# A change to a kernel

A Trainium2 kernel in Tile for eight cores. Each change is traced through the code before it is run; then its result is given, and at the end why.

## The inputs

From the reference program:

~~~python
D_MODEL = 2048
BATCH = 1
SEQ = 256
DEPTH = 2
MLSTM_WIDTH = D_MODEL
MLSTM_HEADS = 4
MLSTM_HEAD_DIM = MLSTM_WIDTH // MLSTM_HEADS
CHUNK = 128
QK_CONV = 5
FGATE_BIAS_LO = 3.0
FGATE_BIAS_HI = 6.0
CONV_WIDTH = D_MODEL
CONV_KERNEL = 31
EPS = 1e-6
_SIZES = (MLSTM_WIDTH,) * 5 + (4 * MLSTM_HEADS,) + (CONV_WIDTH,) * 3 + (D_MODEL,) * 2
N_IN = int(sum(_SIZES))
_OFFSETS = tuple(int(o) for o in np.cumsum(_SIZES)[:-1])
GATE_OFFSET = 5 * MLSTM_WIDTH
kernel_name = "bidir_mlstm_conformer_conv_gated_hybrid"
_drawn_inputs = setup_float32
def setup_float32(seed: int = 0) -> dict:
    key = jax.random.key(0)
    ks = jax.random.split(key, 16)
    f32 = jnp.float32
    L, D, H = DEPTH, D_MODEL, MLSTM_HEADS
    nrm = lambda k, shape, scale: scale * jax.random.normal(k, shape, f32)
    x = nrm(ks[0], (BATCH, SEQ, D), 1.0)
    norm_w = 1.0 + nrm(ks[1], (L, D), 0.02)
    w_in = nrm(ks[2], (L, D, N_IN), D ** -0.5)
    b_in = nrm(ks[3], (L, N_IN), 0.02)
    f_bias = jnp.linspace(FGATE_BIAS_LO, FGATE_BIAS_HI, H, dtype=f32)
    b_in = b_in.at[:, GATE_OFFSET + H:GATE_OFFSET + 2 * H].add(f_bias)
    b_in = b_in.at[:, GATE_OFFSET + 3 * H:GATE_OFFSET + 4 * H].add(f_bias)
    qk_conv_w = nrm(ks[4], (L, QK_CONV, 2 * MLSTM_WIDTH), QK_CONV ** -0.5)
    mlstm_norm_w = 1.0 + nrm(ks[5], (L, MLSTM_WIDTH), 0.02)
    w_a = nrm(ks[6], (L, MLSTM_WIDTH, D), MLSTM_WIDTH ** -0.5)
    dw_w = nrm(ks[7], (L, CONV_KERNEL, CONV_WIDTH), CONV_KERNEL ** -0.5)
    dw_b = nrm(ks[8], (L, CONV_WIDTH), 0.02)
    ln_w = 1.0 + nrm(ks[9], (L, CONV_WIDTH), 0.02)
    ln_b = nrm(ks[10], (L, CONV_WIDTH), 0.02)
    w_b = nrm(ks[11], (L, CONV_WIDTH, D), CONV_WIDTH ** -0.5)
    w_out = nrm(ks[12], (L, D, D), D ** -0.5)
    final_norm_w = 1.0 + nrm(ks[13], (D,), 0.02)
    return {"x": x, "norm_w": norm_w, "w_in": w_in, "b_in": b_in,
            "qk_conv_w": qk_conv_w, "mlstm_norm_w": mlstm_norm_w, "w_a": w_a,
            "dw_w": dw_w, "dw_b": dw_b, "ln_w": ln_w, "ln_b": ln_b, "w_b": w_b,
            "w_out": w_out, "final_norm_w": final_norm_w}
def setup_float32(seed=0):
    import zlib
    import numpy as np
    out = dict(_drawn_inputs(seed))
    spreads = {}
    factors = {'norm_w': 3.038,
     'mlstm_norm_w': 6.278,
     'dw_b': 5.337,
     'ln_w': 8.0,
     'ln_b': 8.0,
     'final_norm_w': 2.778}
    for name, (base, spread) in spreads.items():
        noise = np.random.default_rng([zlib.crc32(name.encode()), seed]).standard_normal(out[name].shape)
        drawn = base * np.exp(spread * noise) if base else spread * noise
        out[name] = __import__('jax').numpy.asarray(drawn.astype(out[name].dtype))
    for name, factor in factors.items():
        out[name] = (out[name] * factor).astype(out[name].dtype)
    return out
def setup_inputs():
    return {k: jnp.asarray(v).astype(jnp.bfloat16) for k, v in setup_float32(0).items()}
~~~

## The kernel

This version passes the check below. Parts that the changes do not touch are left out, as marked.

~~~python
import concourse.bass as bass
from concourse import mybir
from concourse.libnrt import (
    PhysicalAddress,
    get_dma_mask_from_physical,
    logical_to_physical_core_id,
)
BF = mybir.dt.bfloat16
F32 = mybir.dt.float32
AF = mybir.ActivationFunctionType
OP = mybir.AluOpType
AX = mybir.AxisListType
POOL = mybir.EngineType.Pool
L, S, D, KT = 2, 256, 2048, 16
HD = 512
EPS = 1e-6
GATE = 5 * D
NW = 6
PT, HT = 20, 10
ORDER_ONLY = mybir.DependencyInfo(mybir.DependencyClass.NoSync, mybir.DependencyReason.DATA)
SYNC = mybir.DependencyInfo(mybir.DependencyClass.Sync, mybir.DependencyReason.DATA)
N8 = ("core_a", "core_b", "hbm")
GROUPS = [list(range(8))]
R_NW, R_B, R_QK, R_MW, R_DW, R_DB, R_LW, R_LB, R_FW = 0, 2, 22, 42, 44, 106, 108, 110, 112
NROW = 114
Q, K, V, O, ZA, GA_, GB_, ZB, MGA, MGB = range(10)
def sec_off(s):
    return s * D if s < 5 else 5 * D + 16 + (s - 5) * D
def input_shard_spec():
    return {
        "w_a": (None, None, N8), "w_b": (None, None, N8), "w_out": (None, None, N8),
        "mlstm_norm_w": (None, N8), "dw_w": (None, None, N8), "dw_b": (None, N8),
        "ln_w": (None, N8), "ln_b": (None, N8), "final_norm_w": (N8,),
    }
def kernel(tc, ins, outs):
    nc = tc.nc
    out = outs[0][0]
    act, vec, pe, pool = nc.scalar, nc.vector, nc.tensor, nc.gpsimd
    from contextlib import ExitStack
    with ExitStack() as st:
        cp = st.enter_context(tc.sbuf_pool(name="c", bufs=1))
        wp = st.enter_context(tc.sbuf_pool(name="w", bufs=1))
        gp = st.enter_context(tc.sbuf_pool(name="g", bufs=1))
        sp = st.enter_context(tc.sbuf_pool(name="s", bufs=1))
        pacc = st.enter_context(tc.psum_pool(name="pacc", bufs=5))
        psm = st.enter_context(tc.psum_pool(name="psm", bufs=3))
        FR = mybir.dt.float32r
        warm = cp.tile([128, 1], F32, name="warm")
        vec.memset(warm[:], 0.0)
        act.activation(warm[:], warm[:], AF.Tanh)
        onesb = cp.tile([128, 128], BF, name="onesb")
        vec.memset(onesb[:], 1.0)
        ident = cp.tile([128, 128], BF, name="ident")
        pool.affine_select(out=ident[:], in_=onesb[:], pattern=[[-1, 128]], compare_op=OP.is_equal, fill=0.0, base=0, channel_multiplier=1)
        x = ins["x"][0]
        xt = [[sp.tile([128, D // 2], BF, name=f"xt{h}{t}") for t in range(2)] for h in range(2)]
        def load_x(h):
            for t, eng in ((0, nc.sync), (1, nc.sync if h else nc.scalar)):
                eng.dma_start(out=xt[h][t][:], in_=x[t * 128:(t + 1) * 128, h * (D // 2):(h + 1) * (D // 2)])
        load_x(0)
        nw0r = cp.tile([16, 128], BF, name="nw0r")
        nc.scalar.dma_start(out=nw0r[:], in_=ins["norm_w"][0].rearrange("(r c) -> r c", c=128))
        xo = cp.tile([128, 2, 256], BF, name="xo")
        prow = [cp.tile([NROW, 128], BF, name=f"prow{l}") for l in range(L)]
        vbr = [cp.tile([1, 272], BF, name=f"vbr{l}") for l in range(L)]
# ... lines 66 to 91 left out
        ORDER = (GB_, GA_, Q, V, K, O, ZB, ZA, MGB, MGA, "w_b", "w_a", "w_out")
        W = [{}, {}]
        LOADS = [(l, s, h) for l in range(L) for s in ORDER for h in range(2)]
        li = [0]
        def load_half(l, s, h, after=None):
            if s not in W[l]:
                W[l][s] = wp.tile([128, KT, 272], BF, name="w", bufs=NW)
# ... lines 99 to 107 left out
            if after is not None:
                for d in ld:
                    tc.add_manual_dep(d.ins, after.ins.name, SYNC, reason="load order")
        def load_w(after=None, halves=2):
            for _ in range(halves):
                if li[0] >= len(LOADS):
                    return
                load_half(*LOADS[li[0]], after)
                li[0] += 1
# ... lines 117 to 122 left out
        for _ in range(4):
            load_w()
        load_params(1, nc.sync, nc.sync, nc.sync, lambda: pid_s, nc.sync, lambda: pid_s)
        fwr = cp.tile([1, 256], BF, name="fwr")
        nc.sync.dma_start(out=fwr[:], in_=ins["final_norm_w"].rearrange("(o c) -> o c", o=1))
        identf = cp.tile([128, 128], F32, name="identf")
        up = cp.tile([128, 128], F32, name="up")
        lo = cp.tile([128, 128], F32, name="lo")
        onesf = cp.tile([128, 128], F32, name="onesf")
        onesr = cp.tile([128, 128], FR, name="onesr")
        mask = cp.tile([128, 2, 2, 256], BF, name="mask")
        mhalf = cp.tile([128, 2], F32, name="mhalf")
        eps8 = cp.tile([128, 8], F32, name="eps8")
        vec.memset(eps8[:], EPS / 8)
        lgz = cp.tile([128, 4], F32, name="lgz")
        vec.memset(lgz[:], 0.0)
        vec.memset(mhalf[:], -0.5)
        vec.memset(onesf[:], 1.0)
        vec.tensor_copy(onesr[:], onesf[:])
        vec.tensor_copy(identf[:], ident[:])
        def late_constants():
            vec.memset(mask[:], 0.0)
            pool.affine_select(out=up[:], in_=onesf[:], pattern=[[1, 128]], compare_op=OP.is_ge, fill=0.0, base=0, channel_multiplier=-1)
            pool.affine_select(out=lo[:], in_=onesf[:], pattern=[[-1, 128]], compare_op=OP.is_ge, fill=0.0, base=0, channel_multiplier=1)
            for t in range(2):
                pool.affine_select(out=mask[:, 0, t, :], in_=mask[:, 0, t, :], pattern=[[-1, 256]], compare_op=OP.is_ge, fill=-1e30, base=128 * t, channel_multiplier=1)
                pool.affine_select(out=mask[:, 1, t, :], in_=mask[:, 1, t, :], pattern=[[1, 256]], compare_op=OP.is_ge, fill=-1e30, base=-128 * t, channel_multiplier=-1)
        def pairbuf(name):
            return [gp.tile([128, 8, 256], BF, name=f"{name}{j}") for j in range(2)]
        gxs = [gp.tile([128, 8, 2], F32, name=f"gxs{l}") for l in range(L)]
        gcs = [gp.tile([128, 8, 4], F32, name=f"gcs{l}") for l in range(L)]
        psx = [gp.tile([128, 2, 256], BF, name=f"psx{l}") for l in range(L)]
        hsx = [gp.tile([128, 2], F32, name=f"hsx{l}") for l in range(L)]
        gya, gc, gm = pairbuf("gya"), pairbuf("gc"), pairbuf("gm")
        gxj = [pairbuf("gx"), gya]
        shared = [t[:] for t in gxj[0] + gxs + gcs + psx + hsx + gya + gc + gm]
        par, parh, parq, vbb, dgc = [], [], [], [], []
        def make_params(l):
            pt = psm.tile([128, NROW], BF, name="small")
            pe.transpose(pt[:], prow[l][:], ident[0:NROW, 0:NROW])
            p = cp.tile([128, NROW], F32, name=f"par{l}")
            ph = cp.tile([128, NROW], F32, name=f"parh{l}")
            pq = cp.tile([128, NROW], F32, name=f"parq{l}")
            vec.tensor_copy(p[:], pt[:])
            vec.tensor_scalar(ph[:], p[:], 0.5, None, op0=OP.mult)
            vec.tensor_scalar(pq[:], p[:], 0.25, None, op0=OP.mult)
            pv = psm.tile([128, 272], F32, name="small")
            pe.matmul(pv[:], lhsT=onesb[0:1, :], rhs=vbr[l][:], start=True, stop=True)
            vb = cp.tile([128, 272], F32, name=f"vbb{l}")
            vec.tensor_copy(vb[:], pv[:])
            par.append(p)
            parh.append(ph)
            parq.append(pq)
            vbb.append(vb)
        def make_diag(l):
            dd = []
            for j in range(2):
                for a, b_ in ((0, HT), (HT, PT)):
                    d = cp.tile([128, HT, 128], BF, name=f"dgc{j}{a}")
                    n = b_ - a
                    pool.affine_select(out=d[:, 0:n, :],
                                       in_=par[l][:, R_DW + j + 2 * a:R_DW + j + 2 * b_ - 1:2].unsqueeze(2).broadcast_to([128, n, 128]),
                                       pattern=[[0, n], [-1, 128]], compare_op=OP.is_equal, fill=0.0, base=0, channel_multiplier=1)
                    dd.append(d)
            dgc.append(dd)
        def col(t, r, j=0):
            return t[:, r + j:r + j + 1]
        bcast_i = [None]
        def bcast(cols, n, name, exact=False):
            dt_ = F32 if exact else FR
            dg = sp.tile([128, n, 128], dt_, name="dg" + name)
            vec.tensor_tensor(dg[:], identf[:].unsqueeze(1).broadcast_to([128, n, 128]),
                              cols.unsqueeze(2).broadcast_to([128, n, 128]), op=OP.mult)
            ps = psm.tile([128, n * 128], F32, name="small")
            bcast_i[0] = pe.matmul(ps[:], lhsT=(onesf if exact else onesr)[:], rhs=dg[:].rearrange("p a b -> p (a b)"), start=True, stop=True)
            return ps
        hnj = [cp.tile([128, 8, 256], BF, name=f"hn{j}") for j in range(2)]
        nwp = psm.tile([128, 16], BF, name="small")
        pe.transpose(nwp[:], nw0r[:], ident[0:16, 0:16])
        nw0 = cp.tile([128, 16], F32, name="nw0")
        vec.tensor_copy(nw0[:], nwp[:])
        rs4 = cp.tile([128, 2, 2], F32, name="rs4")
        rs0 = cp.tile([128, 2], F32, name="rs0")
        x_i = []
        def x_in(k):
            h, kk = k // 8, k % 8
            tp = psm.tile([128, 256], BF, name="small")
            for t in range(2):
                tp_i = pe.transpose(tp[:, t * 128:(t + 1) * 128], xt[h][t][:, kk * 128:(kk + 1) * 128], ident[:])
            dst = hnj[k % 2][:, k // 2, :]
            x_i.append(vec.tensor_scalar(dst, tp[:], nw0[:, k:k + 1], None, op0=OP.mult))
            return tp_i
        for k in range(8):
            tp_i = x_in(k)
        for h in range(2):
            for t in range(2):
                junk = sp.tile([128, D // 2], BF, name="junk", bufs=2)
                act.activation(junk[:], xt[h][t][:], AF.Square, accum_out=rs4[:, h, t:t + 1])
        cpadv = [cp.tile([128, 286], BF, name=f"cpad{j}") for j in range(2)]
        qkpad = [cp.tile([128, 260], BF, name=f"qkpad{i}") for i in range(4)]
        xres = cp.tile([128, 2, 256], F32, name="xres")
        def rstd_bcast(rr):
            prb = bcast(rr, 2, "r")
            rb = sp.tile([128, 256], F32, name="rb")
            vec.tensor_copy(rb[:], prb[:])
            return rb
        def rstd_of(sums):
            rr = sp.tile([128, 2], F32, name="rr")
            if sums is rs0:
                vec.tensor_scalar(rr[:], sums[:], 1.0 / D, EPS, op0=OP.mult, op1=OP.add)
            else:
                rj = sp.tile([128, 2, 8], F32, name="rj")
                for t in range(2):
                    vec.scalar_tensor_tensor(rj[:, t, :], sums[:, :, t], 1.0 / D, eps8[:], op0=OP.mult, op1=OP.add, accum_out=rr[:, t:t + 1])
            pool.tensor_tensor(rr[:], rr[:], mhalf[:, 0:2], op=OP.pow)
            return rr
        def init_rest():
            for j in range(2):
                tp = psm.tile([128, 256], BF, name="small")
                for t in range(2):
                    pe.transpose(tp[:, t * 128:(t + 1) * 128], xo[:, t, j * 128:(j + 1) * 128], ident[:])
                vec.tensor_copy(xres[:, j, :], tp[:])
            for j in range(2):
                vec.memset(cpadv[j][:], 0.0)
            for i in range(4):
                vec.memset(qkpad[i][:], 0.0)
            late_constants()
        with tc.collective(replica_groups=GROUPS, shared_outs=shared, sems=26) as cc:
            sem_i = [0]
            def bc(dst, src, pat="R p f -> S p R f"):
                s = cc.sems[sem_i[0]]
                sem_i[0] += 1
                inc = cc.remote_dma_broadcast_einops(dst, src, remote_sem=s, repeat=pat)
                cc.wait_inc(s, inc, acquire=[dst])
            def pair(dst, src):
                s = cc.sems[sem_i[0]]
                sem_i[0] += 1
                n = None
                for arm in tc.SwitchCoreId([POOL], n=128):
                    peer = logical_to_physical_core_id(arm.logical ^ 1, arm.node_id_4)
                    pa = PhysicalAddress.from_phys(peer)
                    mask_ = get_dma_mask_from_physical(arm.pa.phys, peer)
                    assert n is None or n == mask_.bit_count()
                    n = mask_.bit_count()
                    cc.remote_dma(dst, src, remote_sem=s, pid=pa.pnc, routing_id=pa.rid, dma_engine_mask=mask_)
                cc.wait_inc(s, n, acquire=[dst])
            for l in range(L):
                if l == 0:
                    xraw = hnj
                    korder = list(range(KT))
                else:
                    xraw = gxj[l - 1]
                    korder = list(range(0, KT, 2)) + list(range(1, KT, 2))
                xk = lambda k: xraw[k % 2][:, k // 2, :]
                def follow(later, *earlier):
                    for e in earlier:
                        tc.add_manual_dep(later.ins, e.ins.name, ORDER_ONLY, reason="issue order")
                def mm(ps, w, j, ks, src, first, last, behind=()):
                    for i, k in enumerate(ks):
                        m = pe.matmul(ps, lhsT=w[:, k, j * 128:(j + 1) * 128], rhs=src(k),
                                      start=(first and i == 0), stop=(last and i == len(ks) - 1))
                        if i == 0:
                            follow(m, *behind)
                    return m
                tail = []
                def proj(s, *behind, load=True):
                    ps = pacc.tile([128, 2, 256], F32, name="acc")
                    for j in range(2):
                        b = list(behind[j]) if j < len(behind) else []
                        m = mm(ps[:, j, :], W[l][s], j, korder, xk, True, True, tail + b)
                        tail[:] = [m]
                    if load:
                        load_w()
                    return ps
                accs = {}
                order4 = [(GB_, 0), (GB_, 1), (GA_, 0), (GA_, 1)]
                for sj in order4:
                    accs[sj] = pacc.tile([128, 256], F32, name="acc")
                for h in range(2):
# ... lines 302 to 309 left out
                    if h == 0:
                        if l == 0:
                            tc.add_manual_dep(vec.tensor_tensor(rs0[:], rs4[:, 0, :], rs4[:, 1, :], op=OP.add).ins, x_i[-1].ins.name,
# ... lines 313 to 325 left out
                P, PH, PQ = par[l], parh[l], parq[l]
                rb2 = rb[:].unsqueeze(1).broadcast_to([128, 2, 256])
                def scaled(ps, *behind):
                    t = sp.tile([128, 2, 256], F32, name="usc", bufs=2)
                    follow(vec.tensor_tensor(t[:], ps[:], rb2, op=OP.mult), *behind)
                    return t
                def biased(dst, u, s, scale=1.0, func=AF.Identity, pb=None, behind=()):
                    pb = pb if pb is not None else P
                    for j in range(2):
                        a_ = act.activation(dst[:, j, :], u[:, j, :], func, bias=col(pb, R_B + 2 * s, j), scale=scale)
                        follow(a_, *behind)
                cb = sp.tile([128, 2, 256], BF, name="cb")
                for j in range(2):
                    ub = sp.tile([128, 256], F32, name="ub", bufs=2)
                    ua = sp.tile([128, 256], F32, name="ua", bufs=2)
# ... lines 341 to 345 left out
                qk = [sp.tile([128, 256], BF, name=f"qk{i}") for i in range(4)]
                def short_conv(si, s):
# ... lines 348 to 351 left out
                    for j in range(2):
                        i = si * 2 + j
                        a = sp.tile([128, 256], F32, name="qacc", bufs=2)
# ... lines 355 to 361 left out
                        tq = sp.tile([128, 256], F32, name="tq", bufs=2)
# ... lines 363 to 365 left out
                vt = sp.tile([128, 2, 256], BF, name="vt")
                gt = sp.tile([128, 2, 4], F32, name="gt")
                for t in range(2):
                    pv = pacc.tile([128, 272], F32, name="acc")
# ... lines 370 to 374 left out
                    vg = sp.tile([128, 16], F32, name="vg", bufs=2)
# ... lines 376 to 379 left out
                lg = sp.tile([128, 2, 2], F32, name="lg")
                fv = gt[:].rearrange("p t (d g) -> p d t g", g=2)
                iv, ff = fv[:, :, :, 0], fv[:, :, :, 1]
                ab = sp.tile([128, 2, 2], F32, name="ab")
# ... lines 384 to 388 left out
                pg = psm.tile([128, 4], F32, name="small")
# ... lines 390 to 392 left out
                gcum = sp.tile([128, 4], F32, name="gcum")
                vec.tensor_copy(gcum[:], pg[:])
                aa = sp.tile([128, 4], F32, name="aa")
# ... lines 396 to 398 left out
                am = sp.tile([128, 4, 256], F32, name="am")
                mx = sp.tile([128, 4], F32, name="mx")
                em = sp.tile([128, 4], F32, name="em")
# ... lines 402 to 407 left out
                wt = sp.tile([128, 4, 256], F32, name="wt")
# ... lines 409 to 412 left out
                for j in range(2):
                    ca = None
                    for tap in range(PT, 31):
                        pr = sp.tile([128, 256], F32, name="cprod", bufs=11) if ca is not None else sp.tile([128, 256], F32, name=f"cacc{j}")
# ... lines 417 to 425 left out
                sco = sp.tile([128, 2, 256], BF, name="sco")
                for t in range(2):
                    ps = psm.tile([128, 256], F32, name="small")
                    for j in range(2):
                        pe.matmul(ps[:], lhsT=qk[j][:, t * 128:(t + 1) * 128], rhs=qk[2 + j][:], start=(j == 0), stop=(j == 1))
                    sco_i = act.activation(sco[:, t, :], ps[:], AF.Copy, scale=0.25 * HD ** -0.5)
                pair(psx[l][:], sco[:])
                csq = sp.tile([128, 2, 256], BF, name="csq")
                for j in range(2):
                    pc = pacc.tile([128, 256], F32, name="acc")
                    for tap in range(PT):
                        pe.matmul(pc[:], lhsT=dgc[l][2 * j + tap // HT][:, tap % HT, :], rhs=cpadv[j][:, tap:tap + 256], start=(tap == 0), stop=(tap == PT - 1))
                    vec.tensor_tensor(cb[:, j, :], pc[:], cacc[j][:], op=OP.add)
                    act.activation(csq[:, j, :], cb[:, j, :], AF.Square)
                pst = psm.tile([128, 4], F32, name="small")
                for qi, srcb in enumerate((cb, csq)):
                    for t in range(2):
                        for j in range(2):
                            pe.matmul(pst[:, qi * 2 + t:qi * 2 + t + 1], lhsT=srcb[:, j, t * 128:(t + 1) * 128], rhs=onesb[:, 0:1], start=(j == 0), stop=(j == 1))
                cst = sp.tile([128, 4], F32, name="cst")
                cst_i = vec.tensor_copy(cst[:], pst[:])
                bc(gcs[l][:], cst[:])
                if l == 0:
                    make_params(1)
                    pfw = psm.tile([128, 256], F32, name="small")
                    pe.matmul(pfw[:], lhsT=onesb[0:1, :], rhs=fwr[:], start=True, stop=True)
                    fwb = cp.tile([128, 256], F32, name="fwb")
                    act.activation(fwb[:], pfw[:], AF.Copy, scale=0.5)
                u = scaled(proj(O, load=False))
                load_w(nmx_i)
                load_w()
                load_w()
                to = sp.tile([128, 2, 256], F32, name="to")
                biased(to, u, O, 0.5, AF.Tanh, PH)
                lst = sp.tile([128, 4], F32, name="lst")
                vec.tensor_reduce(lst[:], gcs[l][:].rearrange("p r c -> p c r"), axis=AX.X, op=OP.add)
                vec.tensor_scalar(lst[:], lst[:], 1.0 / D, None, op0=OP.mult)
                mu, m2 = lst[:, 0:2], lst[:, 2:4]
                ls2 = sp.tile([128, 4], F32, name="ls2")
                vec.tensor_tensor(ls2[:, 0:2], mu, mu, op=OP.mult)
                vec.tensor_tensor(ls2[:, 0:2], m2, ls2[:, 0:2], op=OP.subtract)
                lsa_i = vec.tensor_scalar(ls2[:, 0:2], ls2[:, 0:2], 0.0, EPS, op0=OP.max, op1=OP.add)
                pool.tensor_tensor(ls2[:, 0:2], ls2[:, 0:2], mhalf[:, 0:2], op=OP.pow)
                ssum = sp.tile([128, 2, 256], F32, name="ssum")
                follow(vec.tensor_tensor(ssum[:], sco[:], psx[l][:], op=OP.add), nmx_i)
                den = sp.tile([128, 4], F32, name="den")
                for d in range(2):
                    for t in range(2):
                        i = 2 * d + t
                        w_i = vec.scalar_tensor_tensor(wt[:, i, :], ssum[:, t, :], 1.0, wt[:, i, :], op0=OP.mult, op1=OP.mult, accum_out=den[:, i:i + 1])
                        if i == 0:
                            follow(w_i, lsa_i)
                vec.scalar_tensor_tensor(den[:], den[:], -1.0, den[:], op0=OP.mult, op1=OP.max)
                vec.tensor_tensor(den[:], den[:], em[:], op=OP.max)
                vec.reciprocal(den[:], den[:])
                pt = sp.tile([128, 2, 256], BF, name="pt")
                for t in range(2):
                    vec.tensor_scalar(wt[:, 2 + t, :], wt[:, 2 + t, :], den[:, 2 + t:3 + t], None, op0=OP.mult)
                    pt_i = vec.scalar_tensor_tensor(pt[:, t, :], wt[:, t, :], den[:, t:t + 1], wt[:, 2 + t, :], op0=OP.mult, op1=OP.add)
                ptp = psm.tile([128, 2, 256], BF, name="small")
                for t in range(2):
                    for sb in range(2):
                        ptp_i = pe.transpose(ptp[:, sb, t * 128:(t + 1) * 128], pt[:, t, sb * 128:(sb + 1) * 128], ident[:])
                pT = sp.tile([128, 2, 256], BF, name="pT")
                pT_i = act.activation(pT[:], ptp[:], AF.Copy)
                ph_ = psm.tile([128, 2, 256], F32, name="small")
                for j in range(2):
                    for sb in range(2):
                        ph_i = pe.matmul(ph_[:, j, :], lhsT=vt[:, sb, j * 128:(j + 1) * 128], rhs=pT[:, sb, :], start=(sb == 0), stop=(sb == 1))
                ht = sp.tile([128, 2, 256], F32, name="ht")
                ht_i = vec.scalar_tensor_tensor(ht[:], to[:], 1.0, ph_[:], op0=OP.add, op1=OP.mult)
                ls_i = vec.scalar_tensor_tensor(ls2[:, 2:4], mu, -1.0, ls2[:, 0:2], op0=OP.mult, op1=OP.mult)
                follow(ls_i, pt_i)
                plb = bcast(ls2[:], 4, "l")
                plb_i = bcast_i[0]
                cn = sp.tile([128, 2, 256], F32, name="xt10")
                vec.tensor_tensor(cn[:], cb[:], plb[:, 0:256].unsqueeze(1).broadcast_to([128, 2, 256]), op=OP.mult)
                vec.tensor_tensor(cn[:], cn[:], plb[:, 256:512].unsqueeze(1).broadcast_to([128, 2, 256]), op=OP.add)
                u = scaled(proj(ZB, load=False), pt_i)
                zb = sp.tile([128, 2, 256], F32, name="zb")
                tzb = sp.tile([128, 2, 256], F32, name="xt01")
                biased(zb, u, ZB, 0.25, AF.Identity, PQ, [pT_i])
                biased(tzb, u, ZB, 0.5, AF.Tanh, PH)
                vec.scalar_tensor_tensor(zb[:], tzb[:], 1.0, zb[:], op0=OP.add, op1=OP.mult)
                hsq = sp.tile([128, 2, 256], BF, name="hsq")
                hsq_i = act.activation(hsq[:], ht[:], AF.Square)
                pst = psm.tile([128, 2], F32, name="small")
                for t in range(2):
                    for j in range(2):
                        hst_i = pe.matmul(pst[:, t:t + 1], lhsT=hsq[:, j, t * 128:(t + 1) * 128], rhs=onesb[:, 0:1], start=(j == 0), stop=(j == 1))
                hst = sp.tile([128, 2], F32, name="hst")
                hstc_i = vec.tensor_copy(hst[:], pst[:])
                pair(hsx[l][:], hst[:])
                cv = sp.tile([128, 2, 256], F32, name="xt11")
                tcv = sp.tile([128, 2, 256], F32, name="junk", bufs=2)
                cf = sp.tile([128, 2, 256], BF, name="cf")
                for j in range(2):
                    act.activation(cv[:, j, :], cn[:, j, :], AF.Identity, bias=col(P, R_LB, j), scale=col(P, R_LW, j))
                    act.activation(tcv[:, j, :], cn[:, j, :], AF.Tanh, bias=col(PH, R_LB, j), scale=col(PH, R_LW, j))
                    vec.scalar_tensor_tensor(cv[:, j, :], tcv[:, j, :], 1.0, cv[:, j, :], op0=OP.add, op1=OP.mult)
                    vec.tensor_tensor(cf[:, j, :], cv[:, j, :], zb[:, j, :], op=OP.mult)
                    bc(gc[j][:], cf[:, j, :])
                u = scaled(proj(ZA, [], [ptp_i], load=False), pt_i, ls_i, ht_i)
                load_w(hstc_i)
                za = sp.tile([128, 2, 256], F32, name="za")
                tz = sp.tile([128, 2, 256], F32, name="xt00")
                biased(za, u, ZA, 0.5, AF.Identity, PH, [hsq_i])
                biased(tz, u, ZA, 0.5, AF.Tanh, PH)
                for j in range(2):
                    vec.tensor_scalar(za[:, j, :], za[:, j, :], col(P, R_MW, j), None, op0=OP.mult)
                    vec.scalar_tensor_tensor(za[:, j, :], tz[:, j, :], 1.0, za[:, j, :], op0=OP.add, op1=OP.mult)
                u = scaled(proj(MGB, [ph_i, plb_i], [hst_i], load=False), hstc_i)
                mgb = sp.tile([128, 2, 256], F32, name="mgb")
                biased(mgb, u, MGB, 0.5, AF.Tanh, PH)
                hr = sp.tile([128, 2], F32, name="hr")
                vec.tensor_tensor(hr[:], hst[:], hsx[l][:], op=OP.add)
                vec.tensor_scalar(hr[:], hr[:], 1.0 / HD, 4 * EPS, op0=OP.mult, op1=OP.add)
                pool.tensor_tensor(hr[:], hr[:], mhalf[:, 0:2], op=OP.pow)
                phb = bcast(hr[:], 2, "h")
                phb_i = bcast_i[0]
                vec.tensor_tensor(ht[:], ht[:], za[:], op=OP.mult)
                ya = sp.tile([128, 2, 256], BF, name="ya")
                for j in range(2):
                    ya_i = vec.tensor_tensor(ya[:, j, :], ht[:, j, :], phb[:], op=OP.mult)
                    bc(gya[j][:], ya[:, j, :])
                if l == 0:
                    make_diag(1)
                load_w(ya_i, halves=3)
                u = scaled(proj(MGA, load=False))
                mga = sp.tile([128, 2, 256], F32, name="mga")
                biased(mga, u, MGA, 0.5, AF.Tanh, PH)
                jk = list(range(0, KT, 2)) + list(range(1, KT, 2))
                mg = sp.tile([128, 2, 256], BF, name="mg")
                psa, psb = [], []
                for j in range(2):
                    psb.append(pacc.tile([128, 256], F32, name="acc"))
                    last = mm(psb[j][:], W[l]["w_b"], j, jk, lambda k: gc[k % 2][:, k // 2, :], True, True, tail + ([phb_i] if j else []))
                    tail[:] = [last]
                    vec.scalar_tensor_tensor(mgb[:, j, :], mgb[:, j, :], 1.0, psb[j][:], op0=OP.add, op1=OP.mult)
                for j in range(2):
                    psa.append(pacc.tile([128, 256], F32, name="acc"))
                    last = mm(psa[j][:], W[l]["w_a"], j, jk, lambda k: gya[k % 2][:, k // 2, :], True, True, tail)
                    tail[:] = [last]
                    vec.scalar_tensor_tensor(mga[:, j, :], mga[:, j, :], 1.0, psa[j][:], op0=OP.add, op1=OP.mult)
                    vec.tensor_tensor(mg[:, j, :], mga[:, j, :], mgb[:, j, :], op=OP.add)
                    bc(gm[j][:], mg[:, j, :])
                pso = [pacc.tile([128, 256], F32, name="acc") for _ in range(2)]
                gmk = lambda k: gm[k % 2][:, k // 2, :]
                if l + 1 < L:
                    first_h = []
                    for h in range(2):
                        for j in range(2):
                            m = mm(pso[j][:], W[l]["w_out"], j, jk[8 * h:8 * h + 8], gmk, h == 0, h == 1)
                            first_h.append(m)
                    load_w(first_h[0], halves=1)
                    xw = sp.tile([128, 2, 256], BF, name="xw")
                    xnw = sp.tile([128, 2, 256], F32, name="xt00")
                    for j in range(2):
                        vec.tensor_scalar(xnw[:, j, :], xres[:, j, :], col(par[l + 1], R_NW, j), None, op0=OP.mult)
                    xsq = sp.tile([128, 2, 256], BF, name="xsq")
                    for j in range(2):
                        vec.scalar_tensor_tensor(xw[:, j, :], pso[j][:], col(parh[l + 1], R_NW, j), xnw[:, j, :], op0=OP.mult, op1=OP.add)
                        bc(gxj[l][j][:], xw[:, j, :])
                        vec.scalar_tensor_tensor(xres[:, j, :], pso[j][:], 0.5, xres[:, j, :], op0=OP.mult, op1=OP.add)
                    for j in range(2):
                        act.activation(xsq[:, j, :], xres[:, j, :], AF.Square)
                    pst = psm.tile([128, 2], F32, name="small")
                    for t in range(2):
                        for j in range(2):
                            pe.matmul(pst[:, t:t + 1], lhsT=xsq[:, j, t * 128:(t + 1) * 128], rhs=onesb[:, 0:1], start=(j == 0), stop=(j == 1))
                    xst = sp.tile([128, 2], F32, name="xst")
                    vec.tensor_copy(xst[:], pst[:])
                    bc(gxs[l][:], xst[:])
                    xhi = cp.tile([128, 2, 256], BF, name="xhi")
                    xlo = cp.tile([128, 2, 256], BF, name="xlo")
                    vec.tensor_copy(xhi[:], xres[:])
                    vec.tensor_tensor(xlo[:], xres[:], xhi[:], op=OP.subtract)
                    ident2 = cp.tile([128, 384], BF, name="ident2")
                    vec.memset(ident2[:], 0.0)
                    vec.tensor_scalar(ident2[:, 128:256], ident[:], 2.0, None, op0=OP.mult)
                else:
                    xst = sp.tile([128, 2], F32, name="xst")
                    xf = sp.tile([128, 2, 256], BF, name="xf")
                    xsq = sp.tile([128, 2, 256], BF, name="xsq")
                    for t in range(2):
                        ts_ = slice(t * 128, (t + 1) * 128)
                        for i, src in enumerate((xhi, xlo)):
                            for j in range(2):
                                pe.matmul(pso[t][:], lhsT=src[:, j, ts_], rhs=ident2[:, 128 - 128 * j:384 - 128 * j], start=(i == 0 and j == 0), stop=False)
                    for h in range(2):
                        for t in range(2):
                            ts_ = slice(t * 128, (t + 1) * 128)
                            for i, k in enumerate(jk[8 * h:8 * h + 8]):
                                pe.matmul(pso[t][:], lhsT=gmk(k)[:, ts_], rhs=W[l]["w_out"][:, k, 0:256], start=False, stop=(h == 1 and i == 7))
                    for t in range(2):
                        vec.tensor_tensor(xf[:, t, :], pso[t][:], fwb[:], op=OP.mult)
                        act.activation(xsq[:, t, :], pso[t][:], AF.Square, scale=0.5, accum_out=xst[:, t:t + 1])
                    bc(gxj[l][0][:], xf[:, 0, :])
                    bc(gxs[l][:], xst[:])
                    bc(gxj[l][1][:], xf[:, 1, :])
                    rr = rstd_of(gxs[l])
                    for t in range(2):
                        g = gxj[l][t]
                        for hh in range(2):
                            r0 = 4 * hh
                            act.activation(g[:, r0 + 3:r0 + 4, :], g[:, r0 + 3:r0 + 4, :], AF.Copy, scale=rr[:, t:t + 1])
                            vec.tensor_scalar(g[:, r0:r0 + 3, :], g[:, r0:r0 + 3, :], rr[:, t:t + 1], None, op0=OP.mult)
                            nc.sync.dma_start(out=out[t * 128:(t + 1) * 128, r0 * 256:(r0 + 4) * 256], in_=g[:, r0:r0 + 4, :].rearrange("p r c -> p (r c)"))
~~~

## The check

Each version is built for the chip and then run in the instruction-level simulator with its race detector on. The run must end, and the outputs must be finite and agree with the reference within bounds. A version can fail by a data race, a semaphore race, a deadlock, NaN or inf, wrong values, a read of memory that it has not written, or a refusal by the build. The simulator fills memory that was never written with NaN and refuses most reads of bytes that still belong to an earlier tile. Tile gives a tile its slot at its first write; tiles of one tag take their slots in the order in which the code first writes them, while other ready work may be reordered; a deadlock over slots is found when the kernel is built. The race detector takes semaphore waits and drains, with what follows from them, as order. Queue order serves between TensorE's matmuls and transposes, except in the row-tile case below; on another engine it does not order a compute instruction's write after an earlier compute instruction's read, whatever the distance. It also counts as data races, when nothing orders them, two engines on one PSUM bank and 32-partition quadrant, reads included; two matmuls from different row tiles of one tiling mode into one bank and quadrant; and two Pool instructions in which different Q7 cores both read or both write the same 16 partitions, the cores being counted from each operand's start partition. A wait on an engine's compute instruction covers its earlier compute instructions. Most reads of SBUF or PSUM bytes last written under another tensor's name are refused, padding included.

## Change 1, to the kernel above

~~~diff
--- before.py
+++ after.py
@@ -23,6 +23,7 @@
 GROUPS = [list(range(8))]
 R_NW, R_B, R_QK, R_MW, R_DW, R_DB, R_LW, R_LB, R_FW = 0, 2, 22, 42, 44, 106, 108, 110, 112
 NROW = 114
+ALL, T0, T1 = slice(0, 256), slice(0, 128), slice(128, 256)
 Q, K, V, O, ZA, GA_, GB_, ZB, MGA, MGB = range(10)
 def sec_off(s):
     return s * D if s < 5 else 5 * D + 16 + (s - 5) * D
@@ -149,13 +150,14 @@
                 pool.affine_select(out=mask[:, 1, t, :], in_=mask[:, 1, t, :], pattern=[[1, 256]], compare_op=OP.is_ge, fill=-1e30, base=-128 * t, channel_multiplier=-1)
         def pairbuf(name):
             return [gp.tile([128, 8, 256], BF, name=f"{name}{j}") for j in range(2)]
-        gxs = [gp.tile([128, 8, 2], F32, name=f"gxs{l}") for l in range(L)]
+        gxs = [gp.tile([128, 8, 2 - l], F32, name=f"gxs{l}") for l in range(L)]
+        gxs2 = gp.tile([128, 8, 1], F32, name="gxs2")
         gcs = [gp.tile([128, 8, 4], F32, name=f"gcs{l}") for l in range(L)]
         psx = [gp.tile([128, 2, 256], BF, name=f"psx{l}") for l in range(L)]
         hsx = [gp.tile([128, 2], F32, name=f"hsx{l}") for l in range(L)]
         gya, gc, gm = pairbuf("gya"), pairbuf("gc"), pairbuf("gm")
-        gxj = [pairbuf("gx"), gya]
-        shared = [t[:] for t in gxj[0] + gxs + gcs + psx + hsx + gya + gc + gm]
+        gxj = [pairbuf("gx")] * 2
+        shared = [t[:] for t in gxj[0] + gxs + [gxs2] + gcs + psx + hsx + gya + gc + gm]
         par, parh, parq, vbb, dgc = [], [], [], [], []
         def make_params(l):
             pt = psm.tile([128, NROW], BF, name="small")
@@ -247,7 +249,7 @@
             for i in range(4):
                 vec.memset(qkpad[i][:], 0.0)
             late_constants()
-        with tc.collective(replica_groups=GROUPS, shared_outs=shared, sems=26) as cc:
+        with tc.collective(replica_groups=GROUPS, shared_outs=shared, sems=28) as cc:
             sem_i = [0]
             def bc(dst, src, pat="R p f -> S p R f"):
                 s = cc.sems[sem_i[0]]
@@ -452,9 +454,6 @@
                     fwb = cp.tile([128, 256], F32, name="fwb")
                     act.activation(fwb[:], pfw[:], AF.Copy, scale=0.5)
                 u = scaled(proj(O, load=False))
-                load_w(nmx_i)
-                load_w()
-                load_w()
                 to = sp.tile([128, 2, 256], F32, name="to")
                 biased(to, u, O, 0.5, AF.Tanh, PH)
                 lst = sp.tile([128, 4], F32, name="lst")
@@ -467,7 +466,11 @@
                 lsa_i = vec.tensor_scalar(ls2[:, 0:2], ls2[:, 0:2], 0.0, EPS, op0=OP.max, op1=OP.add)
                 pool.tensor_tensor(ls2[:, 0:2], ls2[:, 0:2], mhalf[:, 0:2], op=OP.pow)
                 ssum = sp.tile([128, 2, 256], F32, name="ssum")
-                follow(vec.tensor_tensor(ssum[:], sco[:], psx[l][:], op=OP.add), nmx_i)
+                ssum_i = vec.tensor_tensor(ssum[:], sco[:], psx[l][:], op=OP.add)
+                follow(ssum_i, nmx_i)
+                load_w(ssum_i)
+                load_w()
+                load_w()
                 den = sp.tile([128, 4], F32, name="den")
                 for d in range(2):
                     for t in range(2):
@@ -526,7 +529,7 @@
                     vec.tensor_tensor(cf[:, j, :], cv[:, j, :], zb[:, j, :], op=OP.mult)
                     bc(gc[j][:], cf[:, j, :])
                 u = scaled(proj(ZA, [], [ptp_i], load=False), pt_i, ls_i, ht_i)
-                load_w(hstc_i)
+                load_w(hstc_i, halves=1)
                 za = sp.tile([128, 2, 256], F32, name="za")
                 tz = sp.tile([128, 2, 256], F32, name="xt00")
                 biased(za, u, ZA, 0.5, AF.Identity, PH, [hsq_i])
@@ -543,7 +546,8 @@
                 pool.tensor_tensor(hr[:], hr[:], mhalf[:, 0:2], op=OP.pow)
                 phb = bcast(hr[:], 2, "h")
                 phb_i = bcast_i[0]
-                vec.tensor_tensor(ht[:], ht[:], za[:], op=OP.mult)
+                htz_i = vec.tensor_tensor(ht[:], ht[:], za[:], op=OP.mult)
+                load_w(htz_i, halves=1)
                 ya = sp.tile([128, 2, 256], BF, name="ya")
                 for j in range(2):
                     ya_i = vec.tensor_tensor(ya[:, j, :], ht[:, j, :], phb[:], op=OP.mult)
@@ -556,27 +560,29 @@
                 biased(mga, u, MGA, 0.5, AF.Tanh, PH)
                 jk = list(range(0, KT, 2)) + list(range(1, KT, 2))
                 mg = sp.tile([128, 2, 256], BF, name="mg")
-                psa, psb = [], []
-                for j in range(2):
-                    psb.append(pacc.tile([128, 256], F32, name="acc"))
-                    last = mm(psb[j][:], W[l]["w_b"], j, jk, lambda k: gc[k % 2][:, k // 2, :], True, True, tail + ([phb_i] if j else []))
+                for j in range(2):
+                    psb = pacc.tile([128, 256], F32, name="acc")
+                    last = mm(psb[:], W[l]["w_b"], j, jk, lambda k: gc[k % 2][:, k // 2, :], True, True, tail + ([phb_i] if j == 0 else []))
                     tail[:] = [last]
-                    vec.scalar_tensor_tensor(mgb[:, j, :], mgb[:, j, :], 1.0, psb[j][:], op0=OP.add, op1=OP.mult)
-                for j in range(2):
-                    psa.append(pacc.tile([128, 256], F32, name="acc"))
-                    last = mm(psa[j][:], W[l]["w_a"], j, jk, lambda k: gya[k % 2][:, k // 2, :], True, True, tail)
-                    tail[:] = [last]
-                    vec.scalar_tensor_tensor(mga[:, j, :], mga[:, j, :], 1.0, psa[j][:], op0=OP.add, op1=OP.mult)
-                    vec.tensor_tensor(mg[:, j, :], mga[:, j, :], mgb[:, j, :], op=OP.add)
-                    bc(gm[j][:], mg[:, j, :])
-                pso = [pacc.tile([128, 256], F32, name="acc") for _ in range(2)]
+                    vec.scalar_tensor_tensor(mgb[:, j, :], mgb[:, j, :], 1.0, psb[:], op0=OP.add, op1=OP.mult)
+                    for ts_ in (ALL,) if j == 0 else (T0, T1):
+                        psa = pacc.tile([128, ts_.stop - ts_.start], F32, name="acc")
+                        last = mm(psa[:], W[l]["w_a"], j, jk, lambda k: gya[k % 2][:, k // 2, ts_], True, True, tail)
+                        tail[:] = [last]
+                        vec.scalar_tensor_tensor(mga[:, j, ts_], mga[:, j, ts_], 1.0, psa[:], op0=OP.add, op1=OP.mult)
+                        vec.tensor_tensor(mg[:, j, ts_], mga[:, j, ts_], mgb[:, j, ts_], op=OP.add)
+                        bc(gm[j][:, :, ts_], mg[:, j, ts_])
                 gmk = lambda k: gm[k % 2][:, k // 2, :]
                 if l + 1 < L:
                     first_h = []
-                    for h in range(2):
-                        for j in range(2):
-                            m = mm(pso[j][:], W[l]["w_out"], j, jk[8 * h:8 * h + 8], gmk, h == 0, h == 1)
-                            first_h.append(m)
+                    pso = [[pacc.tile([128, 128], F32, name="acc") for _ in range(2)] for _ in range(2)]
+                    for j in range(2):
+                        for h in range(2):
+                            for t, ts_ in enumerate((T0, T1)):
+                                m = mm(pso[j][t][:], W[l]["w_out"], j, jk[8 * h:8 * h + 8], lambda k: gmk(k)[:, ts_], h == 0, h == 1, tail)
+                                tail[:] = [m]
+                                if t == 0 and h == 0 and j == 0:
+                                    first_h.append(m)
                     load_w(first_h[0], halves=1)
                     xw = sp.tile([128, 2, 256], BF, name="xw")
                     xnw = sp.tile([128, 2, 256], F32, name="xt00")
@@ -584,9 +590,11 @@
                         vec.tensor_scalar(xnw[:, j, :], xres[:, j, :], col(par[l + 1], R_NW, j), None, op0=OP.mult)
                     xsq = sp.tile([128, 2, 256], BF, name="xsq")
                     for j in range(2):
-                        vec.scalar_tensor_tensor(xw[:, j, :], pso[j][:], col(parh[l + 1], R_NW, j), xnw[:, j, :], op0=OP.mult, op1=OP.add)
+                        for t, ts_ in enumerate((T0, T1)):
+                            vec.scalar_tensor_tensor(xw[:, j, ts_], pso[j][t][:], col(parh[l + 1], R_NW, j), xnw[:, j, ts_], op0=OP.mult, op1=OP.add)
                         bc(gxj[l][j][:], xw[:, j, :])
-                        vec.scalar_tensor_tensor(xres[:, j, :], pso[j][:], 0.5, xres[:, j, :], op0=OP.mult, op1=OP.add)
+                        for t, ts_ in enumerate((T0, T1)):
+                            vec.scalar_tensor_tensor(xres[:, j, ts_], pso[j][t][:], 0.5, xres[:, j, ts_], op0=OP.mult, op1=OP.add)
                     for j in range(2):
                         act.activation(xsq[:, j, :], xres[:, j, :], AF.Square)
                     pst = psm.tile([128, 2], F32, name="small")
@@ -604,30 +612,35 @@
                     vec.memset(ident2[:], 0.0)
                     vec.tensor_scalar(ident2[:, 128:256], ident[:], 2.0, None, op0=OP.mult)
                 else:
-                    xst = sp.tile([128, 2], F32, name="xst")
+                    pso = [pacc.tile([128, 256], F32, name="acc") for _ in range(2)]
                     xf = sp.tile([128, 2, 256], BF, name="xf")
                     xsq = sp.tile([128, 2, 256], BF, name="xsq")
+                    xst = [sp.tile([128, 1], F32, name=f"xst{t}") for t in range(2)]
+                    gxt = [gxs[l], gxs2]
                     for t in range(2):
                         ts_ = slice(t * 128, (t + 1) * 128)
                         for i, src in enumerate((xhi, xlo)):
                             for j in range(2):
-                                pe.matmul(pso[t][:], lhsT=src[:, j, ts_], rhs=ident2[:, 128 - 128 * j:384 - 128 * j], start=(i == 0 and j == 0), stop=False)
-                    for h in range(2):
-                        for t in range(2):
-                            ts_ = slice(t * 128, (t + 1) * 128)
-                            for i, k in enumerate(jk[8 * h:8 * h + 8]):
-                                pe.matmul(pso[t][:], lhsT=gmk(k)[:, ts_], rhs=W[l]["w_out"][:, k, 0:256], start=False, stop=(h == 1 and i == 7))
+                                m = pe.matmul(pso[t][:], lhsT=src[:, j, ts_], rhs=ident2[:, 128 - 128 * j:384 - 128 * j], start=(i == 0 and j == 0), stop=False)
                     for t in range(2):
+                        ts_ = slice(t * 128, (t + 1) * 128)
+                        for i, k in enumerate(jk):
+                            m = pe.matmul(pso[t][:], lhsT=gmk(k)[:, ts_], rhs=W[l]["w_out"][:, k, 0:256], start=False, stop=(i == 15))
+                            if i == 0:
+                                follow(m, *tail)
+                        tail[:] = [m]
                         vec.tensor_tensor(xf[:, t, :], pso[t][:], fwb[:], op=OP.mult)
-                        act.activation(xsq[:, t, :], pso[t][:], AF.Square, scale=0.5, accum_out=xst[:, t:t + 1])
-                    bc(gxj[l][0][:], xf[:, 0, :])
-                    bc(gxs[l][:], xst[:])
-                    bc(gxj[l][1][:], xf[:, 1, :])
-                    rr = rstd_of(gxs[l])
+                        act.activation(xsq[:, t, :], pso[t][:], AF.Square, scale=0.5, accum_out=xst[t][:])
+                        bc(gxt[t][:], xst[t][:])
+                        bc(gxj[l][t][:], xf[:, t, :])
                     for t in range(2):
+                        rj = sp.tile([128, 8], F32, name="rj1", bufs=2)
+                        rt = sp.tile([128, 1], F32, name="rt", bufs=2)
+                        vec.scalar_tensor_tensor(rj[:], gxt[t][:, :, 0], 1.0 / D, eps8[:], op0=OP.mult, op1=OP.add, accum_out=rt[:])
+                        pool.tensor_tensor(rt[:], rt[:], mhalf[:, 0:1], op=OP.pow)
                         g = gxj[l][t]
                         for hh in range(2):
                             r0 = 4 * hh
-                            act.activation(g[:, r0 + 3:r0 + 4, :], g[:, r0 + 3:r0 + 4, :], AF.Copy, scale=rr[:, t:t + 1])
-                            vec.tensor_scalar(g[:, r0:r0 + 3, :], g[:, r0:r0 + 3, :], rr[:, t:t + 1], None, op0=OP.mult)
+                            act.activation(g[:, r0 + 3:r0 + 4, :], g[:, r0 + 3:r0 + 4, :], AF.Copy, scale=rt[:])
+                            vec.tensor_scalar(g[:, r0:r0 + 3, :], g[:, r0:r0 + 3, :], rt[:], None, op0=OP.mult)
                             nc.sync.dma_start(out=out[t * 128:(t + 1) * 128, r0 * 256:(r0 + 4) * 256], in_=g[:, r0:r0 + 4, :].rearrange("p r c -> p (r c)"))
~~~

### Trace

1. Hunks, in order.
- `ALL, T0, T1` are column slices of width 256, 128 and 128.
- `gxs` becomes [128,8,2] and [128,8,1], and `gxs2` [128,8,1] is added. `gxj` names one pair `gx` for both layers; `gya` leaves that role.
- `sems` goes from 26 to 28.
- Three `load_w` calls move from after O to after `ssum_i`.
- The load after `hstc_i` shrinks to one half, and a half is added after `htz_i`.
- The tail becomes w_b j0, w_a j0, w_b j1, then w_a j1 in two column halves. `gm[1]` is sent in two pieces, and `phb_i` now precedes w_b j0.
- Layer 0 w_out uses four [128,128] tiles of tag `acc`.
- Layer 1 w_out finishes token half 0 before half 1, with separate sums, broadcasts and `rt`.

2. Are there enough semaphores? Each `bc` or `pair` takes one. Old, per layer: psx, gcs and hsx 3, gc 2, gya 2, gm 2, gx 2, gxs 1, which is 12, so 24 against 26. Every shared buffer is already a destination in these lines, so the spare two are slack as far as the printed lines show. New: gm takes 3 (j0 `ALL`, j1 `T0`, j1 `T1`). Layer 0 gives 3+2+2+3+2+1 = 13, and layer 1 gives 3+2+2+3+2+2 = 14. The total is 27, so indices 0 to 26 of 28 are used. Each still has one transfer and one wait, so no wait can be met by another transfer's increments.

3. Does reusing `gx` let a peer overwrite what a core still reads? In layer 1 `xraw = gxj[0]`, read by every projection through MGA. A peer's `bc(gxj[1][t][:], xf...)` needs its `pso[t]`, hence all of `gm`, hence this core's `mg`. `mg` multiplies in `mga`, which comes from MGA, whose matmuls follow the earlier projections from Q on through `tail`. The other projections are consumed too: GB/GA through `cf`, Q/K through `wt`, V through `ht`, O through `to`, ZA and ZB through `ya` and `cf`, MGB through `mgb`. The Trainium skill states that matmuls start and complete in program order, so the last reads of `gx` are over before this core's final `gm` piece leaves. The receiver acquires `gm` by `cc.wait_inc`, which carries the order to the peer's send. This closes on data.

4. Who writes `gxs2` and the narrowed `gxs[1]` before the read? `bc(gxt[t][:], xst[t][:])` fills [128,8,1] from a [128,1] source on all eight cores and acquires it; `gxt[t][:, :, 0]` is then [128,8], matching `rj` and `eps8`. `gxs2` is in `shared`. `gxs[0]` keeps width 2, so `rstd_of` with `sums[:, :, t]` still fits layer 0's statistics. `xst0` and `xst1` are written whole by `accum_out`.

5. Are the split `gm[1]` pieces complete? `gm[1][:, :, T0]` covers columns 0–127 of all eight rows, and `T1` covers 128–255. The source `mg[:, 1, ts_]` is [128,128], so the pattern `p R f` has f=128. Bytes are disjoint, and both pieces are acquired. Layer 0 reads `gmk(k)[:, ts_]`, k through all 16 of `jk`; layer 1 reads the same slices as `lhsT`. Layer 1's refill of `gm` needs layer 0's w_out on every core to be over: a peer's layer 1 `mg` depends on every core's `gx`, sent from `xw`, but `gx[0]` uses only `pso[0]`. Does a read for j=1 remain? Layer 1 projections need `gx[1]` as well (odd k), sent from `pso[1]`. Closed.

6. The lambdas capture `ts_`. Does late binding hurt? `mm` calls `src(k)` inside the call, before `ts_` advances, so each group reads its own half. Shapes: `psa` is [128,256] at j=0 and [128,128] twice at j=1, equal to `mga[:, j, ts_]`. Each vector instruction has one PSUM tensor input, as the skill demands.

7. PSUM slots of `acc` (five, a bank each). Write order: psb0, psa0, psb1, psaT0, psaT1, then in layer 0 pso00, pso01, pso10, pso11. The sixth tile needs a release from psb0, whose reader is the `mgb` instruction already traced. The matmul loop j0: (h0,t0),(h0,t1),(h1,t0),(h1,t1), then j1, first writes the tiles in creation order. The two t groups are open together, but in different banks, so `start` on one does not clear the other's bits. Layer 1's four `accs` need releases from `xw` and `xres` readers, which use nothing later on TensorE. No cycle.

8. Layer 1 `pso`: identity matmuls set `start` only at i=0, j=0 per tile, with 256 columns each; w_out adds with `start=False` and stops at i=15. For t=0, `follow(m, *tail)` names the last w_a matmul; for t=1 it names t=0's last matmul. PE may fill `pso[1]` while the vector and scalar engines read `pso[0]`: different banks. The two readers of `pso[t]` share a bank; Tile orders same-bank accesses by different engines.

9. Weight loads: `load_half`'s body is partly left out, so its queue is unknown. The halves moved total 6+1+1 against 6+2 before, and the later 3 and 1 stay, so every later index of `LOADS` is the same. Can `ssum_i` wait on a weight it gates? It needs `sco`, which needs Q and K, and the pair's copy of it; those projections come earlier in the code. Taking five matrices loaded during the early projections, layer 0 loads MGA, w_b, w_a there and layer 1 ZA, MGB, MGA; none feeds `ssum`. `htz_i` needs `ht` and `za`; ZA's projection is earlier, and the half behind `htz_i` is then of w_out or w_b, first used after `ya`. A peer's `psx` send likewise precedes its own gated loads. No cycle appears in the printed lines.

10. `phb_i` before w_b j0: `phb_i` needs `hr`, from `hst` and `hsx`, which w_b does not feed. Its `small` slot is freed by earlier vector readers. No loop.

11. The final scale: `rt` and `rj1` have two slots for two trips. `pool.tensor_tensor` works on [128,1] SBUF operands starting at partition 0, legal for GpSimd. Scalar and vector engines write disjoint rows (3 and 0–2, then 7 and 4–6) before the output DMA. The sum of eight partial squares over D plus 8·EPS/8 equals the old `rr[:, t]`.

12. Values: reordering w_b and w_a leaves each `mgb` and `mga` with its own sums, and `mg` for j uses `mgb` of the same j, already multiplied. The added SBUF tiles are a few 4- to 32-byte rows per partition, so growth is small.

13. Weighing: every new buffer has a writer and an acquire, PSUM order is consistent, and the semaphores suffice with one spare. The riskiest new access is layer 1's remote write into `gx`, closed by the `mg` to `gm` dependency through `mga` and by `cc.wait_inc(s, inc, acquire=[dst])`. The residue is how the unseen load lines meet the moved waits. The forecast is a pass.

Verdict before the run: it passes the check (chance of passing: 86 in 100).

### Result

The version passed the check.

## Why change 1 passed

A near version failed with a data race:

~~~text
concourse.bass_interp.WorkerRaceCondition: Worker process crashed during simulation: 1 (exit code 1), 3 (exit code 1), 4 (exit code 1), 5 (exit code 1), 6 (exit code 1), 7 (exit code 1), 8 (exit code 1)
Worker 1 raised bass_rust.RaceCondition: Multi-core race on gya0_212: prior op issued by core 0, current op issued by core 7 (detected on core 0)
WRITE(gya0_212) without proper synchronization with prior op READ(gya0_212) which is core 0 PE instruction #2074, but this WRITE is only synchronized with core 0 PE instructions through #2058.
[cut]
~~~

From that version to this one:

~~~diff
--- before.py
+++ after.py
@@ -157,5 +157,5 @@
         hsx = [gp.tile([128, 2], F32, name=f"hsx{l}") for l in range(L)]
         gya, gc, gm = pairbuf("gya"), pairbuf("gc"), pairbuf("gm")
-        gxj = [pairbuf("gx"), gya]
+        gxj = [pairbuf("gx")] * 2
         shared = [t[:] for t in gxj[0] + gxs + [gxs2] + gcs + psx + hsx + gya + gc + gm]
         par, parh, parq, vbb, dgc = [], [], [], [], []
~~~

The place most easily broken is layer 1's push of `xf[:, 0, :]`. Token half 0 finishes first: `pso[0]` reads `gmk(k)[:, ts_]` with columns 0–127 only, so a peer may send it after acquiring `gm[0]` and the `T0` piece of `gm[1]`. The `T1` group of w_a may still be reading `gya` on another core.

The near version had `gxj = [pairbuf("gx"), gya]`, so that push landed in `gya[0]`. Its message names core 7's write of `gya0_212` against core 0 PE #2074, ordered only through #2058. Likely #2058 ends the `T0` group and #2074 is the eighth `T1` matmul, the last of that group to read `gya[0]`, if each matmul counts as two ids.

`gxj = [pairbuf("gx")] * 2` lands the push in `gx` instead. The last readers of `gx` are layer 1's projections, MGA the last. The `T0` piece already needs `mga[:, 1, T0]`, hence MGA, and the Trainium skill says matmuls complete in program order. `cc.wait_inc` holds no engine here and makes this core's later accesses of the acquired bytes wait, so for this push the order comes from `gm[0]` and the `T0` piece, and it is enough. The kernel before the change was protected because all of `gm[1]` left after w_a's last j=1 matmul.

On a chip. No chip run of this version is shown, and a pass in the simulator leaves that open.

The trace in hindsight. The forecast was right, and step 3 decided it, through `mga` to MGA. Step 3 is false in "hence all of `gm`": for t=0 only `gm[0]` and the `T0` piece of `gm[1]` are needed, the gap the near version fell into. The same chain holds from the `T0` piece. Step 3 is also false in "`mg` multiplies in `mga`": `mg` is `mga` plus `mgb` by `OP.add`, which leaves the dependency on `mga` as it was. Step 7 is false in "Layer 1's four `accs` need releases from `xw` and `xres` readers": with five slots and four `pso` tiles, the first can take the slot `psaT1` held, so three do. Step 9's "five matrices" is a guess at left-out lines. The result settles the open doubt about the moved loads.

To carry over. When a gathered buffer is split into column pieces and a consumer needs only some of them, recheck each reused receive buffer: the pieces a peer's send really waits for must come after this core's last read of that buffer.
